# Transformer block with pooled and attention branches, gates and squared-ReLU MLP

A Trainium2 kernel in Tile, and a series of changes to it. Each change is traced through the code, then its result is given.

The kernel computes one block over 1024 tokens: query, key and value products, attention with sinks beside a pooling branch, sigmoid gates, an output projection, and a squared-ReLU MLP. Most operands are split into a high and a low part by `split`, and `PASSES` multiplies three of the four combinations on the tensor engine into PSUM banks. The gate, up and down products run as seven block products each, with sums and differences of the weights formed on the vector engine, for gate and up in `Pairs` and for down in `operands`. Tiles come from pools with a fixed number of slots per tag: `gp` has 14 slots of tag `g` and `g3` has 3, and a slot passes on only when the last reader of its tile is done. Two stretches under `tc.manual_schedule` fix the order of the listed engines; elsewhere ready work may be reordered, but first writes within a tag keep code order.

## The inputs

The reference program's inputs, by name, type and shape:

~~~text
x: float32 [1, 1024, 1024]
g_mix_pre: float32 [1, 1024]
w_in: float32 [1, 1024, 3328]
b_in: float32 [1, 3328]
w_pool: float32 [1, 4, 128, 128]
pool_scale: float32 [1, 512]
attn_sinks: float32 [1, 8]
w_branch_pool: float32 [1, 512, 1024]
w_branch_attn: float32 [1, 512, 1024]
w_out: float32 [1, 1024, 1024]
g_mix_post: float32 [1, 1024]
g_mlp_pre: float32 [1, 1024]
w_up: float32 [1, 1024, 4096]
w_down: float32 [1, 4096, 1024]
g_mlp_post: float32 [1, 1024]
~~~

## The kernel

This version passes the check below. Parts that the changes do not touch are left out, as marked.

~~~python
import numpy as np
from contextlib import ExitStack
import concourse.bass as bass
import concourse.tile as tile
from concourse import mybir
from concourse._compat import with_exitstack
F32 = mybir.dt.float32
F32R = mybir.dt.float32r
AF = mybir.ActivationFunctionType
ALU = mybir.AluOpType
AX = mybir.AxisListType
P = 128
S = 1024
D = 1024
NT = S // P
NK = D // P
EPS = 1e-6
NEG = -1e30
WINDOWS = (2, 4, 8, 16)
NH = 8
HD = 64
ROT = 16
THETA = 500000.0
F = 4096
NF = F // P
HEAD_ORDER = (0, 4, 1, 5, 2, 6, 3, 7)
PASSES = ((0, 0), (0, 1), (1, 0))
C_ID = 0
C_MASK = C_ID + P
C_COS = C_MASK + 2 * P
C_SIN = C_COS + NT * 8
C_CNT = C_SIN + NT * 8
C_N = C_CNT + 16
V_G = 0
V_BU = V_G + 8
V_BG = V_BU + 4
V_PS = V_BG + 16
V_GM = V_PS + 4
V_N = V_GM + 8
@with_exitstack
def block_kernel(ctx: ExitStack, tc, xt, x, consts, vecs, sinks, b_qkv, g_post, g_mlp_post,
                 w_qkv, w_u, w_g, w_pool, w_bp, w_ba, w_o, w_up, w_dn, x1_dram, spill, y_dram, wbp_dram, f_dram, r_dram, out):
    nc = tc.nc
    act, dve, pool, pe = nc.scalar, nc.vector, nc.gpsimd, nc.tensor
    cp = ctx.enter_context(tc.tile_pool(name="cp", bufs=1))
    bcp = ctx.enter_context(tc.tile_pool(name="bcp", bufs=2))
    st = ctx.enter_context(tc.tile_pool(name="st", bufs=3))
    wp = ctx.enter_context(tc.tile_pool(name="wp", bufs=6))
    sp = ctx.enter_context(tc.tile_pool(name="sp", bufs=3))
    psa_pool = tc.tile_pool(name="psa", bufs=1, space=bass.MemoryType.PSUM)
    psum = {"pool": psa_pool.__enter__(), "bufs": {"sc": 1, "at": 3, "mm": 3}}
    z_dram, u_dram = (spill[i:j] for i, j in ((0, 16), (16, 20)))
    cnt = [0]
    def nm(s):
        cnt[0] += 1
        return f"{s}_{cnt[0]}"
    def stage(shape):
        return st.tile([P] + shape, F32, tag="st", name=nm("st"))
    def wslot(shape):
        return wp.tile([P] + shape, F32R, tag="wh", name=nm("wh"))
    yp_pool = tc.tile_pool(name="yy", bufs=4, side="right")
    yy = yp_pool.__enter__()
    ga_ = ctx.enter_context(tc.tile_pool(name="ga", bufs=6))
    gp_pool = tc.tile_pool(name="gp", bufs=14, reuse_waits="tile")
    gp = gp_pool.__enter__()
    ap_pool = tc.tile_pool(name="ap", bufs=1)
    ap_ = ap_pool.__enter__()
    def at(tag, bufs, shape, dt=F32):
        if np.prod(shape) == 1024:
            return gp.tile([P] + shape, dt, tag="g", name=nm(tag))
        return ap_.tile([P] + shape, dt, tag=tag, name=nm(tag), bufs=bufs)
    def g32(shape):
        return gp.tile([P] + shape, F32, tag="g", name=nm("g"))
    def gr(shape):
        return gp.tile([P] + shape, F32R, tag="g", name=nm("gr"))
    def bank(tag, shape=None):
        return psum["pool"].tile([P] + (shape or [512]), F32, tag=tag, name=nm(tag), bufs=psum["bufs"][tag])
    def small(n=8, tag="sm"):
        return sp.tile([P, n], F32, tag=tag, name=nm(tag))
    def flat(t):
        return t.rearrange("p a b -> p (a b)")
    def f32(ap):
        return ap.bitcast(F32)
    def split(hi, lo, src, eng=dve, first=None):
        if first is None:
            act.copy(hi, src)
        else:
            first.tensor_copy(hi, src)
        eng.tensor_tensor(lo, src, f32(hi), ALU.subtract)
# ... lines 90 to 104 left out
    ROOT_D = D ** -0.5
# ... lines 106 to 122 left out
    cst = cp.tile([P, C_N], F32, name="cst")
    vec = cp.tile([P, V_N], F32, name="vec")
    ssq = cp.tile([P, NT], F32, name="ssq")
    ms1 = cp.tile([P, NT], F32, name="ms1")
    eps_y = cp.tile([P, NT], F32, name="eps_y")
    cp.tile([P, 40], F32, name="room")
    snk = cp.tile([P, NH], F32, name="snk")
    nsnk = cp.tile([P, NH], F32, name="nsnk")
    r1 = cp.tile([P, NT], F32, name="r1")
    eps = cp.tile([P, 1], F32, name="eps")
    dve.memset(eps, EPS)
    pad = sp.tile([P, 32], F32, name="pad", bufs=1)
    dve.memset(pad, NEG)
    ws_first = stage([768])
    nc.scalar.dma_start(ws_first[:, :512], w_qkv[0][:, :512])
    warm = small(1, "warm")
    act.activation(warm, eps, AF.Identity)
    ident = cst[:, C_ID:C_ID + P]
    from_prev = cst[:, C_MASK:C_MASK + P].bitcast(mybir.dt.uint32)
    own_t = cst[:, C_MASK + P:C_MASK + 2 * P]
    neg = pad[:, :1]
    def bcast(src, n):
        t = bcp.tile([P, 1024], F32, tag="bc", name=nm("bc"))
        nc.sync.dma_start(t[:, :n], src.unsqueeze(0).broadcast_to([P, n]))
        return t
    xpool = tc.tile_pool(name="xp", bufs=16, side="right", reuse_waits="tile")
    xp = xpool.__enter__()
    xs_ = []
    wq, wkv = [], []
    zeros = xp.tile([P, 2, 512], F32R, tag="x", name="zeros")
    dve.memset(f32(zeros[:, 0, :]), 0.0)
    def mm_q(n, k, bq):
        for j, (xh, h) in enumerate(PASSES):
            pe.matmul(bq, xs_[k][n // 4][:, xh, n % 4 * P:(n % 4 + 1) * P], wq[k][:, h, :],
                      start=k == 0 and j == 0, stop=k == NK - 1 and j == 2)
    def bkv_of(n):
        return bkv[n // 2 * 2][:, n % 2, :] if n < 4 else bkv[n][:, 0, :]
    def mm_kv(n, k, joint=False):
        for j, (xh, h) in enumerate(PASSES):
            pe.matmul(bkv_of(n), xs_[k][n // 4][:, xh, n % 4 * P:(n % 4 + 1) * P],
                      wkv[k // 2][:, h, k % 2, :], start=k == 0 and j == 0 and not (joint and n % 2),
                      stop=k == NK - 1 and j == 2 and not (joint and n % 2 == 0))
    bq01 = bank("sc", [2, 512])
# ... lines 166 to 170 left out
    def token_square(n):
        t = at("s8", 3, [D])
        nc.sync.dma_start(t, x[n])
        act.activation(t, t, AF.Square, accum_out=ssq[:, n:n + 1])
    def cast_x(t, xs, gk, c, o):
        d = slice(c.start - o, c.stop - o)
        act.activation(t[:, 0, d], xs[:, c], AF.Identity, scale=gk)
        dve.scalar_tensor_tensor(t[:, 1, d], xs[:, c], gk, f32(t[:, 0, d]), ALU.mult, ALU.subtract)
    QUARTER, FIRST, SECOND = slice(0, 128), slice(0, 512), slice(512, 1024)
    REST = slice(128, 512)
    owed_x = []
    for k in range(NK):
# ... lines 183 to 200 left out
        halves_ = [xp.tile([P, 2, 512], F32R, tag="x", name=nm("x")) for _ in range(2)]
        gk = vec[:, V_G + k:V_G + k + 1]
        q = wslot([2, 512]) if k < 6 else ga_.tile([P, 2, 512], F32R, tag="ga", name=nm("wq"))
        if k % 2 == 0:
            wkv.append(ga_.tile([P, 2, 2, 256], F32R, tag="ga", name=nm("wkv")))
# ... lines 206 to 239 left out
    def pre_qkv(n):
        tf = yy.tile([P, 1024], F32, tag="y", name=nm("y")) if n in (2, 3) else at("qkv", 3, [1024])
# ... lines 242 to 250 left out
        b = sp.tile([P, 10, 2, 8], F32, tag="rb", name=nm("rb"), bufs=1)
# ... lines 252 to 257 left out
    def split_v(src, tag, bufs):
        t = at(tag, bufs, [2, 2, HD], F32R)
        split(t[:, :, 0, :], t[:, :, 1, :], src, pool, pool)
        return t.rearrange("p a l d -> p a (l d)")
# ... lines 262 to 286 left out
    SCALE = HD ** -0.5
    def wide(ap):
        return ap.unsqueeze(1).unsqueeze(1).broadcast_to([P, 2, 2, P])
# ... lines 290 to 307 left out
    def score_prev(n, g):
        s4, other = prev.pop((n, g))
        dve.copy_predicated(s4, wide(from_prev), other)
    def softmax_max(n):
        s8 = scores[n].rearrange("p a b k -> p (a b) k")
        nmx, es, den = (sp.tile([P, NH], F32, tag=t, name=nm(t)) for t in ("nmx", "es", "den"))
# ... lines 314 to 317 left out
    def softmax_exp(n, heads):
        s8, nmx, es, den = soft[n]
        if heads[0] == 0:
            act.activation(es, es, AF.Exp)
        for h in heads:
            act.activation(s8[:, h], s8[:, h], AF.Exp, scale=SCALE, bias=nmx[:, h:h + 1], accum_out=den[:, h:h + 1])
    def softmax_scale(n):
        s8, nmx, es, den = soft.pop(n)
        dve.tensor_tensor(den, den, es, ALU.add)
        dve.reciprocal(den, den)
        dve.tensor_tensor(s8, s8, den.unsqueeze(2).broadcast_to([P, NH, P]), ALU.mult)
# ... lines 329 to 345 left out
    def attend_v(n):
        pt, pc = probs.pop(n)
        yt = yy.tile([P, 2, 4, P], F32, tag="y", name=nm("yt"))
# ... lines 349 to 360 left out
    rb = bcp.tile([P, 1024], F32, tag="bc", name="rb_all")
    def make_rb():
        nc.sync.dma_start(r_dram.rearrange("n p -> p n"), r1)
        nc.sync.dma_start(rb, r_dram.rearrange("n p -> (n p)").unsqueeze(0).broadcast_to([P, S]))
    def load_w(src, shape):
        ws = stage(shape)
        nc.sync.dma_start(ws, src)
        hi, lo = wslot(shape), wslot(shape)
        split(hi, lo, ws)
        return hi, lo
# ... lines 371 to 377 left out
    def xr(k, hl, th):
        return xs_[k][th][:, hl, :]
    OPERAND = {1: "B11", 2: "B21", 3: "B22", 4: "T4", 5: "T1", 6: "T2", 7: "T3"}
    class Pairs:
        def __init__(self, src, big, result, close_first, close0, close1):
            self.src, self.big, self.result = src, big, result
            self.close_first, self.close0, self.close1 = close_first, close0, close1
            self.X = {n: [None] * 4 for n in OPERAND.values()}
            self.raw, self.w, self.sums, self.f0, self.b1 = {}, {}, {}, {}, {}
        def sum_tile(self, p):
            return ga_.tile([P, 2, 4, P], F32, tag="ga", name=nm("ws"))
        def load(self, f, t=None):
            t = stage([NK, P]) if t is None else t
            nc.sync.dma_start(t, self.src[f])
            self.raw[f] = t
        def operand(self, p, i, place=None):
            r0, r1_ = self.raw[2 * p], self.raw.get(2 * p + 1)
            if i in (5, 6, 3):
                if p not in self.sums:
                    self.sums[p] = self.sum_tile(p)
                    dve.tensor_tensor(self.sums[p][:, 0], r1_[:, :4], r1_[:, 4:], ALU.add)
                src, s2 = self.sums[p][:, 0], self.sums[p][:, 1]
                if i == 6:
                    dve.tensor_tensor(s2, src, r0[:, :4], ALU.subtract)
                    src = s2
                elif i == 3:
                    src = r0[:, 4:]
                    dve.tensor_tensor(src, src, s2, ALU.subtract)
            elif i == 7:
                src = r0[:, :4]
                dve.tensor_tensor(src, r0[:, :4], r1_[:, :4], ALU.subtract)
            else:
                src = r0[:, :4] if i == 1 else r0[:, 4:] if i == 2 else r1_[:, 4:]
            if place is None:
                place = self.big if i in (5, 6, 7) and p else wslot
            t = place([2, 4, P])
            split(t[:, 0], t[:, 1], src)
            self.w[p, i] = t
        def prepare(self, p):
            self.load(2 * p)
            self.operand(p, 1)
            self.operand(p, 2)
        def mm(self, b, p, i, kts=range(4), after=False):
            w, xo = self.w[p, i], self.X[OPERAND[i]]
            for kt in kts:
                for j, (wh, xh) in enumerate(PASSES):
                    pe.matmul(b, w[:, wh, kt, :], xo[kt][:, xh, :], start=not after and kt == 0 and j == 0,
                              stop=kt == 3 and j == 2, skip_group_check=after)
        def m1(self, p, b, f=None):
            self.b1[p] = b
            self.mm(b, p, 1)
            self.f0[p] = self.result() if f is None else f
            act.copy(self.f0[p][:, 512:], b)
        def m2(self, p):
            b = self.b1.pop(p)
            self.mm(b, p, 2, after=True)
            self.close_first(self.f0[p][:, :512], b)
        def rest(self, p, f1, b6, b7, b5, done=(), then=None, b4=None):
            f0 = self.f0.pop(p)
            u2 = f0[:, 512:]
            if 6 not in done:
                self.mm(b6, p, 6)
            dve.tensor_tensor(u2, u2, b6, ALU.add)
            if p in self.b1:
                self.f0[p] = f0
                self.m2(p)
            if 7 not in done:
                self.mm(b7, p, 7)
            v7 = f1[:, 512:] if b4 is None else f1[:, :512]
            dve.tensor_tensor(v7, u2, b7, ALU.add)
            if then:
                then()
            self.mm(b5, p, 5)
            dve.tensor_tensor(f1[:, 512:], v7, b5, ALU.add)
            if b4 is None:
                self.mm(b7, p, 4, after=True)
                dve.tensor_tensor(f1[:, :512], u2, b7, ALU.add)
            else:
                self.mm(b4, p, 4)
                dve.tensor_tensor(v7, v7, b4, ALU.add)
            self.close1(2 * p + 1, f1)
            self.mm(b5, p, 3, after=True)
            dve.tensor_tensor(u2, u2, b5, ALU.add)
            self.close0(2 * p, f0)
    wu, wb = {}, {}
    late, todo = [], []
    def flush(todo):
        while todo:
            todo.pop(0)()
    def ar(shape):
        return ga_.tile([P] + shape, F32R, tag="ga", name=nm("ar"))
    def load_wb(gi):
        ws = flat(yy.tile([P, 2, 512], F32, tag="y", name=nm("wb")))
# ... lines 471 to 479 left out
        for dj in range(2):
            todo.append(lambda dj=dj: part(dj))
    def ripe():
        if todo and not held[0]:
            todo.pop(0)()
    def product(p, i):
# ... lines 486 to 488 left out
        for kt in range(4):
            for j, (wh, xh) in enumerate(PASSES):
                pe.matmul(b, w[:, wh, kt, :], xo[kt][:, xh, :], start=kt == 0 and j == 0, stop=kt == 3 and j == 2)
            if kt % 2:
                ripe()
            yield 3 * 0.227
        if i == 1:
            gt.f0[p] = ga_.tile([P, S], F32, tag="ga", name=nm("f"))
# ... lines 497 to 501 left out
    def wb_half(gi, dj):
        if dj == 0:
            wt[gi] = ga_.tile([P, D], F32, tag="ga", name=nm("wt"))
        (whi, wlo), t = wb[gi], wt[gi]
        sl = slice(dj * 512, (dj + 1) * 512)
        b = bank("mm")
        for j, (ph, w) in enumerate(((0, whi), (1, whi), (0, wlo))):
            pe.matmul(b, wpts[0][:, ph, gi, :], w[:, sl], start=j == 0, stop=j == 2)
        yield 3 * 0.227
        act.copy(t[:, sl], b)
        if dj == 1:
            nc.sync.dma_start(wbp_dram[:, :, gi, :].rearrange("m c n -> c m n"),
                              t.rearrange("c (m n) -> c m n", n=P))
    wt, wpts, held = {}, [], [False]
    def x_tile(shape):
        return xp.tile([P] + shape, F32R, tag="x", name=nm("ws"))
    def others():
        for n in range(4, NT):
            flush(late)
            bq[n] = bank("mm")
            for k in range(NK):
                mm_q(n, k, bq[n])
                if n == NT - 1 and k >= 2:
                    ripe()
                yield 3 * 0.227
            if n == NT - 2:
                for p in range(2):
                    gt.load(2 * p)
                load_wb(3)
                for i in (1, 2):
                    for p in range(2):
                        todo.insert(p if i == 1 else len(todo), lambda p=p, i=i: gt.operand(p, i))
            bkv[n] = bank("at" if n == 4 else "mm", [1, 256])
            for k in range(NK):
                mm_kv(n, k)
                if n == NT - 1 and k % 2:
                    ripe()
                yield 3 * 0.12
            if n == 4:
                late.append(lambda: pre_qkv(4))
            else:
                pre_qkv(n)
        wps = stage([4, P])
        nc.sync.dma_start(wps, w_pool)
        wpt = bcp.tile([P, 2, 4, P], F32R, tag="bc", name="wpt")
        wpts.append(wpt)
        todo.insert(0, lambda: split(wpt[:, 0], wpt[:, 1], wps))
        def ask(p):
            todo.append(lambda: gt.operand(p, 1, ar if p % 2 else wslot))
            todo.append(lambda: gt.operand(p, 2, x_tile if p < 6 else ar))
        gt.load(4)
        for p in range(8):
            gi, dj = 3 - p // 2, p % 2
            if p < 6:
                ask(p + 2)
            if dj == 0 and gi:
                load_wb(gi - 1)
            yield from product(p, 1)
            if p < 5:
                gt.load(2 * p + 6)
            if gi not in wb:
                flush(todo)
            yield from wb_half(gi, dj)
            yield from product(p, 2)
    def release():
        held[0] = False
        ripe()
    stream = others()
# ... lines 570 to 593 left out
    def y_place():
        return flat(yy.tile([P, 2, 512], F32, tag="y", name=nm("t")))
    def gate_close(m, f):
        act.activation(f, f, AF.Sigmoid, bias=vec[:, V_BG + m:V_BG + m + 1])
        nc.scalar.dma_start(z_dram[m], f)
    def gate_close0(m, f):
        gate_close1(m, f)
    def gate_close1(m, f):
        dve.tensor_tensor(f, f, rb, ALU.mult)
        gate_close(m, f)
    def gate_result():
        return flat(yy.tile([P, 2, 512], F32, tag="y", name=nm("z")))
    gt = Pairs([w_g[m] for m in range(16)] + [w_u[m] for m in range(4)], ar, gate_result, None, gate_close0, gate_close1)
    raw_x = {}
    def load_x(kt, place):
        for k in (kt, 4 + kt):
            t = place()
            nc.sync.dma_start(t, xt[k])
            raw_x.setdefault(kt, []).append(t)
# ... lines 613 to 630 left out
    def u_sums(p):
        r0, r1_ = gt.raw[2 * p], gt.raw[2 * p + 1]
        t = gt.sums[p] = gt.sum_tile(p)
        dve.tensor_tensor(t[:, 0], r1_[:, :4], r1_[:, 4:], ALU.add)
        dve.tensor_tensor(t[:, 1], t[:, 0], r0[:, :4], ALU.subtract)
        dve.tensor_tensor(r0[:, :4], r0[:, :4], r1_[:, :4], ALU.subtract)
        dve.tensor_tensor(r0[:, 4:], r0[:, 4:], t[:, 1], ALU.subtract)
    def u_split(p, products, place):
        r0, r1_, t = gt.raw[2 * p], gt.raw[2 * p + 1], gt.sums[p]
        src = {6: t[:, 1], 7: r0[:, :4], 5: t[:, 0], 4: r1_[:, 4:], 3: r0[:, 4:]}
        for i in products:
            w = gt.w[p, i] = place([2, 4, P])
            split(w[:, 0], w[:, 1], src[i])
    LOW, HIGH = range(4), range(4, 8)
    with tc.manual_schedule(engines={mybir.EngineType.PE, mybir.EngineType.DVE, mybir.EngineType.Activation}):
# ... lines 646 to 676 left out
        for n in range(NT):
# ... lines 678 to 689 left out
            flush(late)
            held[0] = n == 4
            fill(3.6)
            if n + 2 < NT:
# ... lines 694 to 701 left out
            if n == 5:
                load_x(0, lambda: at("qkv", 3, [S]))
            elif n == 6:
                t0 = build_gate(0, lambda: xp.tile([P, 2, 512], F32R, tag="x", name=nm("T")))
                next(t0)
            elif n == 7:
                next(t0)
                gt.prepare(8)
                gt.load(17)
                load_x(1, y_place)
            held[0] = True
            fill(3.0 if n == NT - 1 else 4.2)
            attend_v(n)
            release()
        gt.prepare(9)
        gt.load(19, ga_.tile([P, NK, P], F32, tag="ga", name=nm("wr")))
        fill(1e3)
        u_sums(8)
        u_split(8, (6, 7, 5), ar)
    ap_pool.__exit__(None, None, None)
    psa_pool.__exit__(None, None, None)
    psum["pool"] = ctx.enter_context(tc.tile_pool(name="ps", bufs=4, space=bass.MemoryType.PSUM,
                                                reuse_waits="tile"))
    psum["bufs"] = {"at": 4, "mm": 4}
    g3_pool = tc.tile_pool(name="g3", bufs=3, reuse_waits="tile")
    g3_ = g3_pool.__enter__()
    def g3(shape, dt=F32):
        return g3_.tile([P] + shape, dt, tag="g3", name=nm("g3"))
    def u_close(p, f1, b6, b7, b5, b4):
        u2 = gt.f0[p][:, 512:]
        dve.tensor_tensor(u2, u2, b6, ALU.add)
        dve.tensor_tensor(f1[:, :512], u2, b7, ALU.add)
        dve.tensor_tensor(f1[:, 512:], f1[:, :512], b5, ALU.add)
        dve.tensor_tensor(f1[:, :512], f1[:, :512], b4, ALU.add)
        nc.scalar.dma_start(u_dram[2 * p - 15], f1)
    def u_last(p, b5):
        f0 = gt.f0.pop(p)
        dve.tensor_tensor(f0[:, 512:], f0[:, 512:], b5, ALU.add)
        nc.scalar.dma_start(u_dram[2 * p - 16], f0)
    def b32(shape):
        return bcp.tile([P] + shape, F32, tag="bc", name=nm("f"))
    with tc.manual_schedule(engines={mybir.EngineType.PE, mybir.EngineType.DVE, mybir.EngineType.Activation,
                                     mybir.EngineType.SP}):
        gt.m1(8, bank("mm"), b32([S]))
        load_x(2, lambda: g32([S]))
        u_sums(9)
        u_split(8, (4,), wslot)
        gt.m1(9, bank("mm"))
        u_split(9, (6, 7, 5), lambda shape: g3(shape, F32R))
        u_split(9, (4,), wslot)
        for p in (8, 9):
            b = gt.b1.pop(p)
            gt.mm(b, p, 2, after=True)
            act.copy(gt.f0[p][:, :512], b)
        ub = {8: [bank("at") for _ in range(4)], 9: [bank("mm") for _ in range(4)]}
        def u_products(kt):
            for p in (8, 9):
                for i, b in zip((6, 7, 5, 4), ub[p]):
                    gt.mm(b, p, i, (kt,))
        u_products(0)
        for kt in (1, 2, 3):
            if kt == 1:
                load_x(3, y_place)
            for _ in build_gate(kt, lambda: gr([2, 512])):
                pass
            if kt == 1:
                for p in (8, 9):
                    u_split(p, (3,), wslot)
            elif kt == 2:
                gt.load(0)
                gt.load(1)
            u_products(kt)
        gt.operand(0, 6)
# ... lines 775 to 778 left out
        u_close(9, uf[1], *ub[9])
        gt.mm(ub[8][2], 8, 3, after=True)
        gt.operand(0, 7)
        gt.mm(ub[9][2], 9, 3, after=True)
        u_last(8, ub[8][2])
        gt.load(2)
        gt.load(3, g3([NK, P]))
        u_last(9, ub[9][2])
    asp = [[None, None], [None, None]]
    def load_attn():
        for kh in range(2):
            for th in range(2):
                ws = stage([2, 512])
                nc.sync.dma_start(ws, y_dram[th][:, 2 * kh:2 * kh + 2])
                hi = xp.tile([P, 2, 512], F32R, tag="x", name=nm("yahi"))
                lo = xp.tile([P, 2, 512], F32R, tag="x", name=nm("yalo"))
                split(hi, lo, ws)
                asp[th][kh] = (hi, lo)
    for p in range(8):
        if p + 1 < 8:
            gt.f0[p + 1] = gate_result()
            nc.sync.dma_start(gt.f0[p + 1], z_dram[2 * p + 2])
        if p > 1:
            gt.load(2 * p)
            gt.load(2 * p + 1, g3([NK, P]) if p > 2 else None)
        for i in (6, 7, 5, 4, 3) if p else (5, 4, 3):
            gt.operand(p, i)
        tag = "at" if p % 2 == 0 else "mm"
        gt.rest(p, gate_result(), bank(tag), bank(tag), bank(tag), then=load_attn if p == 7 else None,
                b4=None if p else bank("mm"))
    zg = {}
    def gate_pair(base, j):
        zg[base, j] = [(g3 if (base, j) == (0, 3) else g32)([2, 512]) for _ in range(2)]
        for th, t in enumerate(zg[base, j]):
            nc.sync.dma_start(t, z_dram[base + 2 * j:base + 2 * j + 2, :, th * 512:(th + 1) * 512]
                              .rearrange("m p n -> p m n"))
    def branch(w, rhs, base, m):
        if m % 2 == 0:
            gate_pair(base, m // 2)
        z = zg[base, m // 2]
        whi, wlo = load_w(w, [4, P])
        bs = [bank("mm"), bank("mm")]
# ... lines 821 to 823 left out
    def pool_part(gi):
        u = yy.tile([P, S], F32, tag="y", name=nm("d"))
# ... lines 826 to 828 left out
        hi = xp.tile([P, S], F32R, tag="x", name=nm("yphi"))
        lo = xp.tile([P, S], F32R, tag="x", name=nm("yplo"))
# ... lines 831 to 840 left out
    W_Q = {(a, b): w_o[4 * b:4 * b + 4, :, 512 * a:512 * a + 512] for a in range(2) for b in range(2)}
# ... lines 842 to 848 left out
    def wo_add(ts, quad):
        for j, t in enumerate(ts):
            pool.dma_start(t, W_Q[quad][2 * j:2 * j + 2].rearrange("k p n -> p k n"), accum_op=ALU.add)
    def a32(shape):
        return ga_.tile([P] + shape, F32, tag="ga", name=nm("s1"))
    def bc32(shape):
        return bcp.tile([P] + shape, F32, tag="bc", name=nm("s3"))
    ysp = {}
    for m in range(8):
        branch(w_ba[m], lambda k, hl, th: asp[th][k // 2][hl][:, k % 2, :], 8, m)
        if m == 4:
            sums = wo_load((1, 0), a32, zg[8, 2][1])
            wo_add(sums, (1, 1))
        if m in (1, 2, 4, 5):
            pool_part({1: 1, 2: 0, 4: 2, 5: 3}[m])
    def merge(j):
        for z, zp in zip(zg[8, j], zg.pop((0, j))):
            dve.tensor_tensor(z, z, zp, ALU.add)
    def merged(kh, th):
        return [zg[8, 2 * kh + j][th] for j in range(2)]
    def x_place(shape):
        return xp.tile([P] + shape, F32R, tag="x", name=nm("wo"))
    b11, b12 = merged(0, 1), merged(0, 0)
    for m in range(8):
        branch(wbp_dram[m], lambda k, hl, th: ysp[k][hl][:, th * 512:(th + 1) * 512], 0, m)
        if m == 4:
            s3 = wo_load((1, 0), bc32, zg[0, 2][1])
            wo_add(s3, (0, 0))
        if m % 2:
            merge(m // 2)
        if m == 0:
            wop[1] = split_pairs(wo_load((0, 0), stage), x_place)
        elif m == 2:
            wop[5] = split_pairs(sums, x_place, zg[0, 1][1])
            wo_add(sums, (0, 0))
        elif m in (4, 6):
            j = m // 2 - 2
            gop.setdefault(1, []).extend(split_pairs(b11[j:j + 1], gr))
            dve.tensor_tensor(b11[j], b11[j], b12[j], ALU.subtract)
    gop[5] = split_pairs(b11, ar)
    xpool.__exit__(None, None, None)
    xqpool = tc.tile_pool(name="xq", bufs=4, side="right", reuse_waits="tile")
    xq = xqpool.__enter__()
    opool = tc.tile_pool(name="wo", bufs=12, side="right", reuse_waits="tile")
    wo = opool.__enter__()
    def o_place(shape):
        return wo.tile([P] + shape, F32R, tag="wo", name=nm("wo"))
    def xq_tile(shape, dt=F32R, name="x1"):
        return xq.tile([P] + shape, dt, tag="x1", name=nm(name))
    def yy_tile(shape, dt=F32R, name="x1"):
        return yy.tile([P] + shape, dt, tag="y", name=nm(name))
# ... lines 900 to 908 left out
    def halves(t):
        return t[:, :512], t[:, 512:]
    hs = [None] * NT
    def wo_mm(i, bs, after=False, blocks=()):
        for t in range(4):
            for kt in range(4):
                for j, (gh, wh) in enumerate(PASSES):
                    pe.matmul(bs[t], gop[i][kt // 2][gh][:, kt % 2, t * P:(t + 1) * P], wop[i][kt // 2][wh][:, kt % 2],
                              start=not after and kt == 0 and j == 0, stop=kt == 3 and j == 2, skip_group_check=after)
                if (t, kt) in blocks:
                    build_first(*blocks[t, kt])
            yield t
    def out_post(n, second):
        t = hs[n]
        src = t[:, :512], second
        xs = stage([D])
        nc.sync.dma_start(xs, x[n])
        r = mean_sq(src, (junk_o, junk_o))
# ... lines 927 to 932 left out
    def square_x1(n):
        t = stage([D])
        nc.sync.dma_start(t, x1_dram[n])
        act.activation(t, t, AF.Square, scale=ROOT_D, accum_out=ms1[:, n:n + 1])
# ... lines 937 to 942 left out
    def gain(k):
        return vec[:, V_GM + k:V_GM + k + 1]
    def split_gain(t, src, k):
        act.activation(t[:, 0, :], src, AF.Identity, scale=gain(k))
        dve.scalar_tensor_tensor(t[:, 1, :], src, gain(k), f32(t[:, 0, :]), ALU.mult, ALU.subtract)
    raw = [None] * 4
    def tr_block(th, k, tag="at"):
        b = bank(tag, [4, P])
        for i in range(4):
            pe.transpose(b[:, i, :], hs[4 * th + i][:, k * P:(k + 1) * P], ident)
        return flat(b)
    def build_first(kt, h):
        if h == 0:
            raw[kt] = ga_.tile([P, 2, 512], F32, tag="ga", name=nm("raw"))
        k = 4 * h + kt
        b = tr_block(0, k, "at" if h else "mm")
        t = gr([2, 512])
        split_gain(t, b, k)
        act.activation(raw[kt][:, h, :], b, AF.Identity, scale=gain(k))
        X["B21" if h else "B11"][kt] = t
    def build_second(kt):
        b12, b22 = tr_block(1, kt), tr_block(1, 4 + kt)
        tmp = g3([2, 512])
        r11, r21 = raw[kt][:, 0, :], raw[kt][:, 1, :]
        t3, t2 = tmp[:, 0, :], tmp[:, 1, :]
        act.activation(t3, b12, AF.Identity, scale=gain(kt))
        dve.scalar_tensor_tensor(r11, b12, gain(kt), r11, ALU.mult, ALU.subtract)
        dve.scalar_tensor_tensor(t2, b22, gain(4 + kt), r11, ALU.mult, ALU.subtract)
        dve.scalar_tensor_tensor(t3, b22, gain(4 + kt), t3, ALU.mult, ALU.subtract)
        t = ar([2, 512])
        split_gain(t, b22, 4 + kt)
        X["B22"][kt] = t
        second_parts(kt, (("T2", t2), ("T3", t3)))
        dve.tensor_tensor(r21, r21, t2, ALU.subtract)
    def second_parts(kt, parts):
        for name, src in parts:
            t = (xq_tile([2, 512], name=name) if kt == 0 else
                 fp.tile([P, 2, 512], F32R, tag="T", name=nm(name)))
            split(t[:, 0, :], t[:, 1, :], src)
            X[name][kt] = t
    def build_third(kt):
        second_parts(kt, (("T1", raw[kt][:, 0, :]), ("T4", raw[kt][:, 1, :])))
    def up_close_first(f, b):
        act.activation(f, b, AF.Relu)
    f_odd = {}
    def up_close0(m, f):
        act.activation(f[:, 512:], f[:, 512:], AF.Relu)
        act.activation(f, f, AF.Square)
        def store():
            g = f_odd.pop(m + 1)
            t = (g3 if m < 14 else g32)([2, 512])
            s4 = bcp.tile([P, 1024], F32, tag="bc", name=nm("s4"))[:, :512]
            dve.tensor_tensor(t[:, 0, :], f[:, 512:], g[:, 512:], ALU.add)
            dve.tensor_tensor(t[:, 1, :], t[:, 0, :], f[:, :512], ALU.subtract)
            dve.tensor_tensor(f[:, 512:], f[:, :512], f[:, 512:], ALU.subtract)
            dve.tensor_tensor(s4, g[:, :512], t[:, 1, :], ALU.subtract)
            fd = f_dram[m // 2]
            q = nc.sync if m < NF - 2 else nc.scalar
            q.dma_start(fd[:, 4:6, :], t)
            q.dma_start(fd[:, 0:2, :], f.rearrange("p (a b) -> p a b", b=512))
            q.dma_start(fd[:, 6, :], s4)
        stores.append(store)
    stores = []
    def flush():
        while stores:
            stores.pop()()
    def up_close1(m, f):
        act.activation(f, f, AF.Relu)
        act.activation(f, f, AF.Square)
        f_odd[m] = f
        nc.scalar.dma_start(f_dram[m // 2][:, 2:4, :], f.rearrange("p (a b) -> p a b", b=512))
    def up_big(shape):
        return yy_tile(shape, name="wx")
    class UpPairs(Pairs):
        def sum_tile(self, p):
            return bcp.tile([P, 2, 4, P], F32, tag="bc", name="ws_first") if p == 0 else super().sum_tile(p)
    made = []
    def up_result():
        made.append(0)
        return (g3 if len(made) == 7 else g32)([S])
    up = UpPairs(w_up, up_big, up_result, up_close_first, up_close0, up_close1)
    X = up.X
    X4, Y4 = [bank("at") for _ in range(4)], [bank("mm") for _ in range(4)]
    b21, b22 = merged(1, 1), merged(1, 0)
    for n in range(4, NT):
        hs[n] = yy_tile([D], F32)
    for t in wo_mm(1, X4):
        act.copy(hs[4 + t][:, :512], X4[t])
    for p_, q_ in zip(b11, b22):
        dve.scalar_tensor_tensor(p_, p_, -1.0, q_, ALU.mult, ALU.subtract)
    gop[6] = split_pairs(b11, gr)
    wop[6] = split_pairs(sums, wslot)
    wo_add(sums, (0, 1))
# ... lines 1036 to 1039 left out
    for p_, q_ in zip(b12, b22):
        dve.tensor_tensor(p_, q_, p_, ALU.subtract)
    gop[7] = split_pairs(b12, gr)
    wop[7] = split_pairs(s3, o_place)
    gpost_b = bcast(g_post, D)
    act.activation(gpost_b[:, :512], gpost_b[:, :512], AF.Identity, scale=-0.5)
    act.activation(gpost_b[:, 512:], gpost_b[:, 512:], AF.Identity, scale=0.5)
    junk_o = bcp.tile([P, 1024], F32, tag="bc", name="junk_o")[:, :512]
# ... lines 1048 to 1053 left out
    gop[2] = split_pairs(b21, ar)
    wop[2] = split_pairs(wo_load((0, 1), stage), gr)
    for p_, q_ in zip(b11, b21):
        dve.scalar_tensor_tensor(p_, p_, -1.0, q_, ALU.mult, ALU.subtract)
    gop[4] = split_pairs(b11, gr)
    wop[4] = split_pairs(wo_load((1, 1), stage), gr)
    for p in range(3):
        up.prepare(p)
# ... lines 1062 to 1064 left out
    Y4 = [bank("mm") for _ in range(4)]
    p2 = wo_mm(2, Y4, False, {(3, 0): (1, 0), (3, 2): (2, 0)})
    p4 = wo_mm(4, X4, True, {(2, 2): (0, 0), (3, 0): (3, 0)})
    for t in p2:
# ... lines 1069 to 1072 left out
    for t in (3,):
        out_post(4 + t, X4[t])
    opool.__exit__(None, None, None)
    fpool = tc.tile_pool(name="fp", bufs=12, side="right", reuse_waits="tile")
    fp = fpool.__enter__()
    NP = NF // 2
    NF0 = 7
    A_OF = {1: 0, 7: 1, 2: 2, 4: 3, 5: 4, 6: 5, 3: 6}
    B_OF = {"B11": (0, 0), "B12": (0, 1), "B21": (1, 0), "B22": (1, 1)}
    NS = NF // 4
# ... lines 1083 to 1085 left out
    def f_block(c, s_):
        return f_rows[s_, c]
    def w_block(name, s_):
        h, dj = B_OF[name]
        return w_rows[s_, h][:, :, dj * 512:(dj + 1) * 512]
    for p in range(3, NF0):
        up.load(2 * p, fp.tile([P, NK, P], F32, tag="T", name=nm("wr")))
    for p in (3, 4):
        for i in (1, 2):
            up.operand(p, i)
    up.load(0)
    up.load(1)
    def first_kt(kt):
        up.mm(b6, 0, 6, (kt,))
        up.mm(b7, 0, 7, (kt,))
# ... lines 1101 to 1131 left out
        up.operand(0, i)
    first_kt(2)
    up.m2(6)
    first_kt(3)
    def load_pair(p):
        up.load(2 * p)
        up.load(2 * p + 1, g3([NK, P]))
    load_pair(1)
    up.rest(0, bcp.tile([P, S], F32, tag="bc", name="f1_first"), b6, b7, bank("at"), done=(6, 7),
            b4=bank("mm"))
    for p in range(1, NP):
        first = p < NF0
        for i in (6, 7, 5, 4, 3) if first else (1, 6, 2, 7, 5, 4, 3):
            up.operand(p, i)
        tag = "at" if p % 2 == 0 else "mm"
        if p == NP - 1:
            for s_, (ft, wt) in ((0, (stage([2, 512]), stage([2, 512]))), (1, (stage([2, 512]), g3([2, 512]))),
                                 (2, (g32([2, 512]), g32([2, 512])))):
                nc.sync.dma_start(ft, f_block(A_OF[1], s_))
                nc.sync.dma_start(wt, w_block("B11", s_))
                early_raw[s_] = ft, wt
            fo = wslot([2, 512]), wslot([2, 512])
            split(*fo, early_raw[0][0])
            wo_ = gr([2, 512]), gr([2, 512])
            split(*wo_, early_raw[0][1])
            opers[1, 0] = fo, wo_
# ... lines 1158 to 1165 left out
        flush()
        up.rest(p, g32([S]), bank(tag), bank(tag), bank(tag))
    flush()
    gfin_b = bcast(g_mlp_post, D)
    act.activation(gfin_b, gfin_b, AF.Identity, scale=-0.5)
    fpool.__exit__(None, None, None)
    g3_pool.__exit__(None, None, None)
    gp_pool.__exit__(None, None, None)
    xqpool.__exit__(None, None, None)
    yp_pool.__exit__(None, None, None)
    rpool = tc.tile_pool(name="rp", bufs=24, side="right", reuse_waits="tile")
    rp = rpool.__enter__()
    dl = ctx.enter_context(tc.tile_pool(name="dl", bufs=16, reuse_waits="tile"))
    def acc4(name):
        return [dl.tile([P, 512], F32, tag="acc", name=nm(name), bufs=16) for _ in range(4)]
    def raw_tile():
        return dl.tile([P, 2, 512], F32, tag="raw", name=nm("raw"), bufs=4)
    sq = sp.tile([P, 2, NT], F32, tag="fsq", name="fsq", bufs=1)
    rr = sp.tile([P, NT], F32, tag="frr", name="frr", bufs=1)
    junk = dl.tile([P, 512], F32, tag="junk", name="junk", bufs=1)
    res, xf = {}, {}
    def resident(name, s_):
        t = rp.tile([P, 2, 512], F32, tag="w", name=nm(name))
        nc.sync.dma_start(t, w_block(name, s_))
        res[name, s_] = t
    def streamed(name, s_):
        t = raw_tile()
        nc.sync.dma_start(t, w_block(name, s_))
        return t
    def operands(i, s_):
        if i == 1 and s_ in early_raw:
            ft, wt = early_raw[s_]
        else:
            ft = raw_tile()
            nc.sync.dma_start(ft, f_block(A_OF[i], s_))
            if i == 1:
                resident("B11", s_)
                if s_ - 3 in early_raw:
                    resident("B11", s_ - 3)
                wt = res["B11", s_]
            elif i == 5:
                resident("B12", s_)
                wt = res["B11", s_]
                dve.tensor_tensor(wt, res["B12", s_], wt, ALU.subtract)
            elif i == 2:
                wt = streamed("B21", s_)
            elif i == 3:
                wt = res["B22", s_]
            elif i == 6:
                resident("B22", s_)
                wt = res["B11", s_]
                dve.tensor_tensor(wt, res["B22", s_], wt, ALU.subtract)
            elif i == 7:
                wt = res["B12", s_]
                dve.tensor_tensor(wt, res["B22", s_], wt, ALU.subtract)
            else:
                wt = streamed("B21", s_)
                dve.tensor_tensor(wt, wt, res["B11", s_], ALU.subtract)
        fo = wslot([2, 512]), wslot([2, 512])
        split(*fo, ft)
        wo_ = ar([2, 512]), ar([2, 512])
        split(*wo_, wt)
        opers[i, s_] = fo, wo_
    def down_mm(i, s_, bs, after, order):
        for s2, k2, t in order:
            fo, wo_ = opers[i, s2]
            for j, (fh, wh) in enumerate(PASSES):
                pe.matmul(bs[t], fo[fh][:, k2, t * P:(t + 1) * P], wo_[wh][:, k2, :],
                          start=not after and s2 == 0 and k2 == 0 and j == 0,
                          stop=s2 == NS - 1 and k2 == 1 and j == 2, skip_group_check=after)
    def fin_sq(n, dj, v):
        act.activation(junk, v, AF.Square, scale=ROOT_D, accum_out=sq[:, dj, n:n + 1])
    def fin_gain(dj, o, v):
        dve.tensor_tensor(o, v, gfin_b[:, dj * 512:(dj + 1) * 512], ALU.mult)
    def fin_half(n, dj, v):
        fin_sq(n, dj, v)
        fin_gain(dj, v, v)
    def load_x1(n):
        t = rp.tile([P, 2, 512], F32, tag="w", name=nm("xf"))
        nc.sync.dma_start(flat(t), x1_dram[n])
        xf[n] = t
    def add_eps(ns, dj):
        dve.tensor_tensor(sq[:, dj, ns], sq[:, dj, ns], eps_y[:, ns], ALU.add)
    def fin_out(n, hv):
        for dj in (1, 0):
            o = xf[n][:, dj, :]
            dve.scalar_tensor_tensor(o, hv[dj][n % 4], rr[:, n:n + 1], o, ALU.mult, ALU.add)
            (nc.scalar if dj and n == NT - 1 else nc.sync).dma_start(out[n][:, dj * 512:(dj + 1) * 512], o)
    PRODUCTS = (1, 5, 6, 3, 7, 2, 4)
    LATE = 3
# ... lines 1256 to 1258 left out
    AHEAD = 2
# ... lines 1260 to 1316 left out
    def fm(w, nm_):
        kk = w.shape[0] // P
        return c(w.reshape(kk, P, nm_, P).transpose(2, 1, 0, 3))
# ... lines 1320 to 1355 left out
def kernel(**inputs):
# ... lines 1357 to 1360 left out
    for name, arr in _layout(inputs):
        arrays[f"in_{name}_dram"] = np.ascontiguousarray(arr)
        args.append(nc.dram_tensor(f"in_{name}_dram", arr.shape, F32, kind="ExternalInput").ap())
    x1 = nc.dram_tensor("x1_dram", (NT, P, D), F32, kind="Internal").ap()
    spill = nc.dram_tensor("spill_dram", (20, P, S), F32, kind="Internal").ap()
    yd = nc.dram_tensor("y_dram", (2, P, 4, 512), F32, kind="Internal").ap()
    wbp = nc.dram_tensor("wbp_dram", (8, P, 4, P), F32, kind="Internal").ap()
    fd = nc.dram_tensor("f_dram", (NF // 2, P, 7, 512), F32, kind="Internal").ap()
    rd = nc.dram_tensor("r_dram", (NT, P), F32, kind="Internal").ap()
    out = nc.dram_tensor("out_0_dram", (NT, P, D), F32, kind="ExternalOutput").ap()
# ... lines 1371 to 1375 left out
~~~

## The check

Each version is built for the chip and then run in the instruction-level simulator with its race detector on. The run must end, and the outputs must be finite and agree with the reference within bounds. A version can fail by a data race (a PSUM bank conflict among them), a semaphore race, a deadlock, NaN or inf, wrong values, a read of memory that it has not written, or a refusal by the build. The simulator fills memory that was never written with NaN and refuses most reads of bytes that still belong to an earlier tile. Tile gives a tile its slot at its first write; tiles of one tag take their slots in the order in which the code first writes them, while other ready work may be reordered; a deadlock over slots is found when the kernel is built.

## Change 1, to the kernel above

~~~diff
--- before.py
+++ after.py
@@ -990,7 +990,7 @@
         act.activation(f, f, AF.Square)
         def store():
             g = f_odd.pop(m + 1)
-            t = (g3 if m < 14 else g32)([2, 512])
+            t = g32([2, 512])
             s4 = bcp.tile([P, 1024], F32, tag="bc", name=nm("s4"))[:, :512]
             dve.tensor_tensor(t[:, 0, :], f[:, 512:], g[:, 512:], ALU.add)
             dve.tensor_tensor(t[:, 1, :], t[:, 0, :], f[:, :512], ALU.subtract)
~~~

The change makes the tile `t` in `store()` of `up_close0` come from the `g` tag of `gp` for every `m`, instead of from `g3` when `m < 14`. Two things are to be checked: whether a `gp` slot comes free for each `t` without waiting on work ordered behind it, and whether the `up_result` tiles held through `stores` leave `gp` enough slots until `flush()` has run.

`build_first` puts four `B11` and four `B21` tiles into `gp` through `gr`, and products 1 and 2 read them up to p = 15. `first = p < NF0` keeps operands 1 and 2 of pairs 0 to 6 out of the loop, and `up.m2(6)` stands before `up.rest(0, ...)`, so seven `up_result` tiles are live by then. The seventh is in `g3`, six are in `gp`. That is 8 + 6 = 14 slots, all taken. The `flush()` at p = 1 runs `store()` for m = 0, and its `t` is a fifteenth tile.

The result `f` of pair 0 is still read after the first write of `t`, by the subtractions and by `q.dma_start(fd[:, 0:2, :], ...)`, so it cannot go first. The results of pairs 1 to 5 wait for their own `rest` and `store()`. `up.rest(p, g32([S]), ...)` at p = 1 writes an `f1` that stands behind `t` in the tag's order.

So `t` waits for slots that only `t` itself, or work behind it, can free. The circle closes at the first `store()`, and the build deadlocks.

Verdict: it deadlocks.

Result: the version deadlocked.

~~~text
DeadlockException: Deadlock detected!
Tile g_887_5145 (needed by I-5147, InstTensorTensor from kernel.py::995) is waiting for a slot of tag 'g' of pool 'gp' (bufs=14); all of that tag's slots are held by g_811_4667, g_817_4700, g_823_4733, g_825_4748, g_833_4814, g_844_4866, gr_774_4520, gr_785_4558, gr_788_4574, gr_791_4591, gr_813_4674, gr_815_4683, gr_819_4707, gr_821_4716.
Tile wh_925_5455 (needed by I-5456, InstTensorCopy from kernel.py::86) is waiting for a slot of tag 'wh' of pool 'wp' (bufs=6); all of that tag's slots are held by wh_883_5134, wh_884_5138, wh_897_5241, wh_898_5245, wh_911_5348, wh_912_5352.
Tile g3_943_5574 (needed by I-5575, InstDMACopy from kernel.py::391) is waiting for a slot of tag 'g3' of pool 'g3' (bufs=3); all of that tag's slots are held by g3_857_4948, g3_914_5357, g3_928_5464.
[cut]
~~~

## Change 2, to the kernel above

~~~diff
--- before.py
+++ after.py
@@ -747,7 +747,7 @@
         u_sums(9)
         u_split(8, (4,), wslot)
         gt.m1(9, bank("mm"))
-        u_split(9, (6, 7, 5), lambda shape: g3(shape, F32R))
+        u_split(9, (6, 7, 5), gr)
         u_split(9, (4,), wslot)
         for p in (8, 9):
             b = gt.b1.pop(p)
~~~

The change places the operands of products 6, 7 and 5 of `u_split(9, ...)` in `gp` through `gr` instead of in `g3`. Two things are to be checked: whether the 14 slots of `gp` hold these three tiles beside those of `load_x(2, ...)` and `build_gate` until `u_products(3)` has read them, and whether the fixed engine order lets every later `g` tile get its slot.

`build_gate(kt, lambda: gr([2, 512]))` runs for kt = 1, 2 and 3. `u_products(kt)` multiplies by products 6, 7, 5 and 4, whose operands are `T2`, `T3`, `T1` and `T4`, so each kt places four tiles: 12 in all. `gt.rest` reads them until p = 7, so none goes inside this block. The three tiles of `u_split(9, (6, 7, 5), gr)` are read by every `u_products(kt)`, last by `u_products(3)`. Even with the pair of `load_x(2, ...)` gone, 3 + 12 = 15 tiles want 14 slots.

After kt = 1 and kt = 2 the tag holds 3 + 8 = 11. Three tiles of `build_gate(3)` fill it, and the fourth must wait for a weight tile of pair 9. `u_products` takes `for p in (8, 9)`, so pair 8 reads all four operands of kt = 3 before pair 9 reads any. The order of PE is fixed here, so these reads cannot be swapped.

The fourth operand waits for pair 9's kt = 3 products, those stand behind pair 8's, and pair 8's need the fourth operand. No slot ever comes free: a deadlock.

Verdict: it deadlocks.

Result: the version deadlocked.

~~~text
DeadlockException: Deadlock detected!
Tile gr_392_2285 (needed by I-2286, InstTensorCopy from kernel.py::86) is waiting for a slot of tag 'g' of pool 'gp' (bufs=14); all of that tag's slots are held by gr_363_2105, gr_364_2108, gr_365_2111, gr_377_2184, gr_378_2187, gr_379_2190, gr_380_2193, gr_383_2231, gr_384_2234, gr_385_2237, gr_386_2240, gr_389_2276, gr_390_2279, gr_391_2282.
If the tiles on a line above must be live at the same time, raise bufs= for their tag or give some of them another tag.
  line 1371, in kernel: with tile.TileContext(nc) as tc:
~~~

## Change 3, to the kernel above

~~~diff
--- before.py
+++ after.py
@@ -990,7 +990,7 @@
         act.activation(f, f, AF.Square)
         def store():
             g = f_odd.pop(m + 1)
-            t = (g3 if m < 14 else g32)([2, 512])
+            t = g32([2, 512])
             s4 = bcp.tile([P, 1024], F32, tag="bc", name=nm("s4"))[:, :512]
             dve.tensor_tensor(t[:, 0, :], f[:, 512:], g[:, 512:], ALU.add)
             dve.tensor_tensor(t[:, 1, :], t[:, 0, :], f[:, :512], ALU.subtract)
@@ -1016,11 +1016,7 @@
     class UpPairs(Pairs):
         def sum_tile(self, p):
             return bcp.tile([P, 2, 4, P], F32, tag="bc", name="ws_first") if p == 0 else super().sum_tile(p)
-    made = []
-    def up_result():
-        made.append(0)
-        return (g3 if len(made) == 7 else g32)([S])
-    up = UpPairs(w_up, up_big, up_result, up_close_first, up_close0, up_close1)
+    up = UpPairs(w_up, up_big, lambda: g32([S]), up_close_first, up_close0, up_close1)
     X = up.X
     X4, Y4 = [bank("at") for _ in range(4)], [bank("mm") for _ in range(4)]
     b21, b22 = merged(1, 1), merged(1, 0)
@@ -1145,7 +1141,7 @@
             up.operand(p, i)
         tag = "at" if p % 2 == 0 else "mm"
         if p == NP - 1:
-            for s_, (ft, wt) in ((0, (stage([2, 512]), stage([2, 512]))), (1, (stage([2, 512]), g3([2, 512]))),
+            for s_, (ft, wt) in ((0, (stage([2, 512]), stage([2, 512]))), (1, (stage([2, 512]), g32([2, 512]))),
                                  (2, (g32([2, 512]), g32([2, 512])))):
                 nc.sync.dma_start(ft, f_block(A_OF[1], s_))
                 nc.sync.dma_start(wt, w_block("B11", s_))
~~~

The change moves each `t` of `m < 14` in `store()`, the seventh `up_result` tile and the second tile of `early_raw[1]` from `g3` to `gp`. Two things are to be checked: whether the seventh result gets a `gp` slot before anything that must free one waits on it, and whether `gp` holds its `early_raw` tiles, `wo_` and the results together at `p == NP - 1`.

`gp` holds four `B11` and four `B21` tiles, read by products 1 and 2 up to p = 15. `first = p < NF0` keeps those operands of pairs 0 to 6 out of the loop, and `up.m2(6)` stands before `up.rest(0, ...)`, so `m1` makes seven results before any `rest`. All seven now come from `g32`: 8 + 7 = 15 tiles for 14 slots. The seventh is first written by `act.copy(self.f0[p][:, 512:], b)` and finds 8 + 6 = 14 slots taken.

The earliest result to go is that of pair 0, whose last reader is `q.dma_start(fd[:, 0:2, :], ...)` in `store()`. That follows the write of `t`, now also a `g` tile, which stands behind the seventh result in the tag's order. Results 1 to 5 need a `t` of their own. So the seventh result waits for pair 0, pair 0 for `t`, and `t` for the seventh result.

`t` alone would also find no slot, but its turn in the tag comes later. The `early_raw` tiles and `wo_` at `p == NP - 1` stand further back still and are never reached. The build deadlocks.

Verdict: it deadlocks.

Result: the version deadlocked.

~~~text
DeadlockException: Deadlock detected!
Tile g_857_4948 (needed by I-4949, InstTensorCopy from kernel.py::430) is waiting for a slot of tag 'g' of pool 'gp' (bufs=14); all of that tag's slots are held by g_811_4667, g_817_4700, g_823_4733, g_825_4748, g_833_4814, g_844_4866, gr_774_4520, gr_785_4558, gr_788_4574, gr_791_4591, gr_813_4674, gr_815_4683, gr_819_4707, gr_821_4716.
Tile st_929_5466 (needed by I-5467, InstDMACopy from kernel.py::935) is waiting for a slot of tag 'st' of pool 'st' (bufs=3); all of that tag's slots are held by st_899_5248, st_913_5355, st_927_5462.
Tile wh_912_5352 (needed by I-5353, InstTensorCopy from kernel.py::86) is waiting for a slot of tag 'wh' of pool 'wp' (bufs=6); all of that tag's slots are held by wh_846_4884, wh_883_5134, wh_884_5138, wh_897_5241, wh_898_5245, wh_911_5348.
[cut]
~~~

## Change 4, to the kernel above

~~~diff
--- before.py
+++ after.py
@@ -782,7 +782,7 @@
         gt.mm(ub[9][2], 9, 3, after=True)
         u_last(8, ub[8][2])
         gt.load(2)
-        gt.load(3, g3([NK, P]))
+        gt.load(3, g32([NK, P]))
         u_last(9, ub[9][2])
     asp = [[None, None], [None, None]]
     def load_attn():
@@ -800,7 +800,7 @@
             nc.sync.dma_start(gt.f0[p + 1], z_dram[2 * p + 2])
         if p > 1:
             gt.load(2 * p)
-            gt.load(2 * p + 1, g3([NK, P]) if p > 2 else None)
+            gt.load(2 * p + 1, g32([NK, P]) if p > 2 else None)
         for i in (6, 7, 5, 4, 3) if p else (5, 4, 3):
             gt.operand(p, i)
         tag = "at" if p % 2 == 0 else "mm"
~~~

The change loads the odd-numbered gate weights, `gt.load(3)` and `gt.load(2 * p + 1)` for `p > 2`, into `gp` through `g32` instead of into `g3`. Two things are to be checked: whether `gp` has a slot for each such load while `gt.X` operands occupy theirs, and whether `gt.operand` releases each raw tile before the next `g` tile in code order needs its slot.

`build_gate` for kt = 1, 2 and 3 leaves 12 operand tiles in `gp`, four for each kt, read until `gt.rest` of p = 7. The pair from `load_x(2, ...)` feeds kt = 2, which is built before `gt.load(3)`. Two of the 14 slots thus serve the loads, which come in the order 3, 7, 9, 11, 13, 15; weight 5 goes to `stage`, since p = 2 passes `None`. Weights 3 and 7 take the two slots.

In `operand` the last reader of an odd raw tile is the split of product 4, from `r1_[:, 4:]`; product 3 reads only `r0` and the sums. Load 9 at p = 4 needs `operand(1, 4)`, load 11 needs `operand(3, 4)`, load 13 `operand(4, 4)` and load 15 `operand(5, 4)`, each in an earlier pass.

Those splits, and the sums and product 7 that also read the tile, wait for their loads and for `wh` and `ga` slots, freed by earlier splits and by earlier matmuls. These matmuls read resident operands and write PSUM banks, while `gate_result` draws on `yy`, so none needs a later `g` tile. The first `gate_pair` tiles follow load 15 and take slots that weights 13 and 15 or the operands of the last `gt.rest` free. Every wait points backwards.

Verdict: it passes the check.

Result: the version passed the check.
